# A change to a kernel

A Trainium2 kernel in Tile. Each change is traced through the code before it is run; then its result is given, and at the end why.

## The inputs

From the reference program:

~~~python
D_MODEL = 1024
BATCH = 1
SEQ = 256
DEPTH = 2
GRID_W = 64
Q_BLOCK = 128
HEAD_DIM = 64
ROPE_THETA = 10000.0
EPS = 1e-6
NEG_INF = -1e30
A_HEADS = 8
A_KV_HEADS = 2
B_HEADS = 8
B_BRANCHES = ((128, 1), (512, 4), (2048, 16))
NUM_BUCKETS = 32
REL_MAX_DISTANCE = 1024
C_HEADS = 16
C_Q_RANK = 256
C_KV_RANK = 128
C_NOPE_DIM = 64
C_ROPE_DIM = 32
C_V_DIM = 64
D_FF = 4 * D_MODEL
A_Q_W = A_HEADS * HEAD_DIM
A_KV_W = A_KV_HEADS * HEAD_DIM
B_W = B_HEADS * HEAD_DIM
AB_IN_W = A_Q_W + 2 * A_KV_W + 3 * B_W
AB_OUT_IN = A_Q_W + B_W
C_DOWN_W = C_Q_RANK + C_KV_RANK + C_ROPE_DIM
C_QK_DIM = C_NOPE_DIM + C_ROPE_DIM
C_OUT_IN = C_HEADS * C_V_DIM
N_EVEN = (DEPTH + 1) // 2
N_ODD = DEPTH // 2
N_EVEN_2 = (DEPTH + 1) // 2
N_ODD_2 = DEPTH // 2
MIX_WIDTH = D_MODEL
HALF = MIX_WIDTH // 2
ML_HEADS = 4
ML_HD = HALF // ML_HEADS
ML_CHUNK = 64
FOX_HEADS = 8
FOX_HD = HALF // FOX_HEADS
FOX_QBLOCK = 128
SSM_HEADDIM = 64
SSM_HEADS = HALF // SSM_HEADDIM
SSM_GROUPS = 2
SSM_CONV = 4
def setup_inputs(seed=0):
    out = dict(first_inputs(seed))
    for name, value in second_inputs(seed + 1).items():
        if name != "x":
            out[name + "_2"] = value
    return out
def setup_inputs(seed=0):
    import zlib
    import numpy as np
    out = dict(_drawn_inputs(seed))
    spreads = {}
    factors = {'norm_mix_g': 7.033,
     'a_q_norm_g': 8.0,
     'a_k_norm_g': 8.0,
     'c_q_norm_g': 8.0,
     'c_kv_norm_g': 8.0,
     'ev_ml_norm_2': 8.0,
     'od_conv_b_2': 8.0,
     'od_d_skip_2': 8.0,
     'od_ssm_norm_2': 8.0,
     'od_pool_b_2': 8.0,
     'od_pool_scale_2': 3.003,
     'ffn_conv_b_2': 6.512}
    for name, (base, spread) in spreads.items():
        noise = np.random.default_rng([zlib.crc32(name.encode()), seed]).standard_normal(out[name].shape)
        drawn = base * np.exp(spread * noise) if base else spread * noise
        out[name] = __import__('jax').numpy.asarray(drawn.astype(out[name].dtype))
    for name, factor in factors.items():
        out[name] = (out[name] * factor).astype(out[name].dtype)
    return out
~~~

## The kernel

This version passes the check below. Parts that the changes do not touch are left out, as marked.

~~~python
import math
from contextlib import ExitStack
import numpy as np
import concourse.bass as bass
import concourse.tile as tile
from concourse import mybir
from concourse._compat import with_exitstack
F32 = mybir.dt.float32
F32R = mybir.dt.float32r
AF = mybir.ActivationFunctionType
ALU = mybir.AluOpType
AX = mybir.AxisListType
P = 128
S = 256
D = 1024
KT = D // P
# ... lines 17 to 19 left out
RAWS = 3
# ... lines 21 to 25 left out
    return np.concatenate([np.arange(a, b) for a, b in spans])
def _mla_q_cols(pair):
    out = []
    for h in (2 * pair, 2 * pair + 1):
# ... lines 30 to 33 left out
        rope = [x1, x2, x2, x1]
        out += [nope, *rope] if h % 2 == 0 else [*rope, nope]
    return np.concatenate(out)
def weight_plan():
    plan = []
    def xs(name, idx, cols, kts=range(KT), nk=4):
# ... lines 40 to 56 left out
    def ffn(idx):
        cc = lambda t: _cols((128 * t, 128 * t + 128), (N_FF2 + 128 * t, N_FF2 + 128 * t + 128))
        xs("ffn_w_up_2", idx, np.concatenate([cc(0), cc(1)]))
        for i in range(1, 11):
            ws("ffn_w_up_2", idx, cc(2 * i))
            ws("ffn_w_up_2", idx, cc(2 * i + 1))
            if i >= 2:
                down("ffn_w_down_2", idx, [2 * (i - 2), 2 * (i - 2) + 1])
        for d in (9, 10):
            down("ffn_w_down_2", idx, [2 * d, 2 * d + 1])
# ... lines 67 to 100 left out
def lay_weights(inputs):
    parts, sizes = [], []
    src = {}
# ... lines 104 to 115 left out
    for name, idx, kts, cols in weight_plan():
        if "|" in name:
# ... lines 118 to 120 left out
            b = np.concatenate([block("c_w_uq", 0, [0, 1], qc), block("c_w_ukv", 0, [0], kn)], axis=1)
# ... lines 122 to 124 left out
        sizes.append(b.shape[1])
    return np.concatenate(parts), sizes
def shape_tables():
    f = np.float32
    t = {}
    def angles(pos, dim):
        inv = f(10000.0) ** (-np.arange(0, dim, 2, dtype=f) / f(dim))
        return pos.astype(f)[:, None] * inv[None, :].astype(f)
    def tok(a):
        return a.reshape(2, P, -1).transpose(1, 0, 2).reshape(P, -1).astype(f)
    row, col = np.repeat(np.arange(4), 64), np.tile(np.arange(64), 4)
    ang = np.concatenate([angles(row, 32), angles(col, 32)], axis=-1)
    c, s = np.cos(ang).astype(f), np.sin(ang).astype(f)
    t["rope_ax"] = np.concatenate([tok(np.concatenate([c, c], 1)), tok(np.concatenate([-s, s], 1))], axis=1)
    ang = angles(np.arange(S), 32)
    c, s = np.cos(ang).astype(f), np.sin(ang).astype(f)
    t["rope_k"] = np.concatenate([tok(np.concatenate([c, c], 1)), tok(np.concatenate([-s, s], 1))], axis=1)
    sc = f(96.0 ** -0.5)
    rope = np.concatenate([c.T, c.T, -s.T, s.T], 0) * sc
    ones = np.full((64, S), sc, f)
    t["rope_q"] = np.concatenate([np.concatenate([ones, rope], 0), np.concatenate([rope, ones], 0)], axis=1).astype(f)
    off = np.arange(-255, 256)
    n = np.abs(off)
    nf = np.maximum(n, 1).astype(f)
# ... lines 149 to 161 stand in the diff
    t["mask_s"] = np.concatenate([np.where(i[:, None] <= i[None, :], 0, NEG).astype(f), z], 1)
    pw = np.zeros((4, S, S), f)
    tt = np.arange(S)
    for g, w in enumerate((2, 4, 8, 16)):
        for a in range(S):
# ... lines 167 to 171 left out
    t["ident"] = np.eye(P, dtype=f)
    return {k: np.ascontiguousarray(v, dtype=f) for k, v in t.items()}
class Kern:
    def __init__(self, ctx, tc, a, sizes, stop=None):
# ... lines 176 to 178 left out
        self.wraw = pool("wraw", RAWS)
# ... lines 180 to 182 left out
        self.scrp = pool("scr", 1)
        self.gb = pool("gb", 2)
        self.tn = pool("tn", 24)
        psum = bass.MemoryType.PSUM
# ... lines 187 to 189 left out
        self.dram = pool("dram", 1, space=bass.MemoryType.DRAM)
        self.bg, self.bgcost, self.marks, self.deferred = [], 0.0, set(), []
        self.sizes = sizes
        self.off = np.concatenate([[0], np.cumsum([P * n for n in sizes])]).tolist()
        self.raw, self.w = {}, {}
        self.n_dma = self.n_split = self.n_free = 0
        self.freed = set()
        self.blocks = {}
        for i, (name, idx, *_) in enumerate(weight_plan()):
# ... lines 199 to 202 left out
    def ps(self, shape, kind="s"):
        pool = {"acc": self.p_acc, "s": self.p_s, "o": self.p_o}[kind]
        return pool.tile(shape, F32, tag=kind, name=kind)
    def scr(self, shape):
        return self.scrp.tile(shape, F32, tag="s4", name="s4", bufs=3)
    def scr2(self, shape):
        return self.scrp.tile(shape, F32, tag="s2", name="s2", bufs=5)
    def tiny(self, n):
        return self.tn.tile([P, n], F32, tag="tiny", name="tiny")
# ... lines 212 to 219 stand in the diff
                out=t[:, :n], in_=self.a["weights"][self.off[i]:self.off[i + 1]].rearrange("(p n) -> p n", p=P)
            )
            self.raw[i] = t
            self.n_dma += 1
    def split_step(self):
        i = self.n_split
        n = self.sizes[i]
# ... lines 227 to 231 left out
        raw = self.raw[i]
        a, b = self.part, min(self.part + SUB, n)
        self.nc.scalar.activation(out=hi[:, a:b], in_=raw[:, a:b], func=AF.Copy)
        self.nc.vector.tensor_tensor(out=lo[:, a:b], in0=raw[:, a:b], in1=hi[:, a:b].bitcast(F32), op=ALU.subtract)
        self.part = b
        if b == n:
            del self.raw[i]
            self.part = 0
            self.n_split += 1
            self.dmas()
    def can_split(self):
        return self.n_split < min(self.n_free + RING, len(self.sizes))
    def piece(self, name, nk):
        i = self.blocks[name].pop(0)
        while self.n_split <= i:
            assert self.can_split(), (name, i, self.n_free)
            self.split_step()
        n = self.sizes[i]
# ... lines 250 to 254 left out
        while self.n_free in self.freed:
# ... lines 256 to 282 left out
    def defer(self, ns, fn):
        self.deferred.append([ns, fn])
    def flush(self):
        while self.deferred:
            self.deferred.pop(0)[1]()
    def wait(self, mark):
        while mark not in self.marks:
            yield None
    def need(self, *marks):
        for mark in marks:
            while mark not in self.marks:
# ... lines 294 to 297 left out
    def mm(self, out, lhsT, rhs, start=True, stop=True):
        self.nc.tensor.matmul(out, lhsT=lhsT, rhs=rhs, start=start, stop=stop)
    def tr(self, out, in_):
        self.nc.tensor.transpose(out, in_, self.ident)
    def mm3x(self, out, xh, xl, wh, wl, start, stop):
        self.mm(out, xh, wh, start, False)
        self.mm(out, xh, wl, False, False)
        self.mm(out, xl, wh, False, stop)
    def mm3w(self, out, xh, xl, wh, wl, start, stop):
        self.mm(out, wh, xh, start, False)
        self.mm(out, wh, xl, False, False)
        self.mm(out, wl, xh, False, stop)
    def split_from(self, hi, lo, src):
        self.nc.scalar.activation(out=hi, in_=src, func=AF.Copy)
        self.nc.vector.tensor_tensor(out=lo, in0=src, in1=hi.bitcast(F32), op=ALU.subtract)
    def xt_tile(self):
        t = self.xp.tile([P, 2, KT, S], F32R, tag="xt", name="xt")
        return t
    def unit_x(self, w, xt, ncols, npieces, post, mid=None, kind="acc"):
# ... lines 317 to 324 stand in the diff
                    pieces.append(self.piece(w, nk))
# ... lines 326 to 331 stand in the diff
                if h == 1:
                    self.free(pieces[j])
            post(h, acc)
    def unit_w(self, w, xt, post, kind="acc", nkt=KT):
        pc = self.piece(w, nkt)
        _, wh, wl = pc
        acc = self.ps([P, 2, S], kind)
        for j in range(2):
            for kt in range(nkt):
                self.mm3w(acc[:, j], xt[:, 0, kt], xt[:, 1, kt], wh[:, kt, j * P:j * P + P],
                          wl[:, kt, j * P:j * P + P], kt == 0, kt == nkt - 1)
                self.tick(3 * 109)
        self.free(pc)
        post(acc)
    def down_piece(self, acc, pc, x, h, start, stop, cs=(0, 1)):
        _, wh, wl = pc
# ... lines 348 to 354 left out
    def down_last(self, acc, pcs, xs, post, mid, start=False):
        n = len(pcs)
        for h in range(2):
            for c in range(2):
                for i in range(n):
                    if h == 1 and c == 1 and i == n - 1:
                        mid()
                    self.down_piece(acc, pcs[i], xs[i], h, start and i == 0, i == n - 1, (c,))
                post(h, c, acc[h][c])
# ... lines 364 to 383 stand in the diff
        return g
    def rms_part(self, h, g, dst):
        nc, res = self.nc, self.res
        ss = self.tiny(2)
        junk = self.scr2([P, 512])
        for c in range(2):
            nc.scalar.activation(out=junk, in_=res[:, h, c * 512:c * 512 + 512], func=AF.Square,
                                 accum_out=ss[:, c:c + 1])
        tot = self.tiny(1)
        nc.vector.tensor_tensor(out=tot, in0=ss[:, 0:1], in1=ss[:, 1:2], op=ALU.add)
        rs = self.rstd(tot, 1.0 / D, 0)
        for c in range(2):
            sl = slice(c * 512, c * 512 + 512)
            nc.vector.scalar_tensor_tensor(out=dst[:, sl], in0=res[:, h, sl], scalar=rs, in1=g[:, sl],
                                           op0=ALU.mult, op1=ALU.mult)
    def ln_part(self, h, g, b, st):
        nc, res = self.nc, self.res
        mv = self.tiny(2)
        nc.vector.bn_aggr(out=mv, in_=st)
        rs = self.rstd(mv[:, 1:2], 1.0, 1)
        for c in range(2):
            sl = slice(c * 512, c * 512 + 512)
            nc.vector.scalar_tensor_tensor(out=res[:, h, sl], in0=res[:, h, sl], scalar=mv[:, 0:1], in1=g[:, sl],
                                           op0=ALU.subtract, op1=ALU.mult)
            nc.vector.scalar_tensor_tensor(out=res[:, h, sl], in0=res[:, h, sl], scalar=rs, in1=b[:, sl],
                                           op0=ALU.mult, op1=ALU.add)
    def tr_half(self, src, xt, h, cs=(0, 1)):
        for c in cs:
            p = self.ps([P, 4, P])
            for k in range(4):
                kt = 4 * c + k
                self.tr(p[:, k], src[:, kt * P:kt * P + P])
            t = slice(h * P, h * P + P)
            self.split_from(xt[:, 0, 4 * c:4 * c + 4, t], xt[:, 1, 4 * c:4 * c + 4, t], p)
    def ffn(self, xt, part_b, gated, layer, post, mid):
        up_w, down_w = [((n + "_2") if gated else n, layer) for n in (("ffn_w_up", "ffn_w_down") if gated else ("mlp_w1", "mlp_w2"))]
        nc = self.nc
        hT = self.xp.tile([P, 4, 2, 2, S], F32R, tag="xt", name="hT")
        if gated:
            cw = self.lay.tile([P, 22, 2, 4], F32, tag="cw", name="cw")
            nc.sync.dma_start(out=cw, in_=self.a["ffn_conv"][layer].rearrange("p (t g f) -> p t g f", t=22, g=2))
            nu = 22
        else:
            nu = 16
        def up_mlp(u, p):
            r = self.lay.tile([P, 512], F32, tag="r", name="r", bufs=2)
# ... lines 430 to 450 left out
        up = up_ffn if gated else up_mlp
        slot = (lambda u: u // 2) if gated else (lambda u: u)
# ... lines 453 to 459 left out
        self.unit_x(up_w, xt, 512, 2, post0, part_b, kind="s")
# ... lines 461 to 490 left out
    def exp_rows(self, p, src, nb, hh, n, scale=1.0):
# ... lines 492 to 496 left out
    def attend(self, npairs, prep, logits, v, out, name, add=None, causal=False):
# ... lines 498 to 500 left out
        def stage_s(i, h):
            n = P if causal and h == 0 else S
            ps = self.ps([P, 2, S])
# ... lines 504 to 512 left out
            else:
                for j in range(2):
                    nb = self.tiny(1)
                    nc.vector.tensor_tensor_reduce(out=pr[:, j, :n], in0=ps[:, j, :n], in1=add(i, h, j), scale=-1.0,
                                                   scalar=3e38, op0=ALU.add, op1=ALU.min, accum_out=nb)
                    self.exp_rows(pr[:, j, :n], pr[:, j, :n], nb, j, n, scale=-1.0)
        def stage_t(i, h):
            if h == 0:
                pt[i] = self.scr([P, 2, 2, S])
            nk = 1 if causal and h == 0 else 2
            pr = pm.pop((i, h))
            ps = self.ps([P, 2, 2, P])
            for j in range(2):
                for k in range(nk):
                    self.tr(ps[:, j, k], pr[:, j, k * P:k * P + P])
            yield 2 * nk * 109
            dst = pt[i][:, :, 0:nk, h * P:h * P + P]
            if h == 0:
                nc.scalar.activation(out=dst, in_=ps[:, :, 0:nk], func=AF.Copy)
            else:
                nc.vector.tensor_copy(out=dst, in_=ps[:, :, 0:nk])
        def stage_o(i):
            t = pt.pop(i)
            o = self.ps([P, S], "o")
            if causal:
                for j in range(2):
                    self.mm(o, v(i, j, 0), t[:, j, 0], j == 0, False)
                for j in range(2):
                    self.mm(o[:, P:], v(i, j, 1), t[:, j, 1, P:], False, j == 1)
                yield 6 * 216
            else:
                for j in range(2):
                    for k in range(2):
                        self.mm(o, v(i, j, k), t[:, j, k], j + k == 0, j + k == 2)
                yield 4 * 432
# ... lines 548 to 565 stand in the diff
        src = [None, None]
        box = {}
        def post(h, c, acc):
            sl = slice(c * 512, c * 512 + 512)
            nc.vector.tensor_tensor(out=self.res[:, h, sl], in0=acc, in1=self.res[:, h, sl], op=ALU.add)
            if c == 1:
                src[h] = self.res[:, h] if in_place else self.scr([P, D])
                self.rms_part(h, g, src[h])
        def mid():
            box["xt"] = self.xt_tile()
            self.tr_half(src[0], box["xt"], 0)
        def part_b():
            self.tr_half(src[1], box["xt"], 1)
        return post, mid, part_b, box
    def close_ln(self, which, layer, last=False):
        nc = self.nc
        g = self.gain(f"{which}_g_2", layer * D)
        b = self.gain(f"{which}_b_2", layer * D)
        box = {}
        st = [self.tiny(12), self.tiny(12)]
        def post(h, c, acc):
            sl = slice(c * 512, c * 512 + 512)
            nc.vector.scalar_tensor_tensor(out=self.res[:, h, sl], in0=self.res[:, h, sl], scalar=ALPHA, in1=acc,
                                           op0=ALU.mult, op1=ALU.add)
            nc.vector.bn_stats(out=st[h][:, 6 * c:6 * c + 6], in_=self.res[:, h, sl])
            if c == 1:
                self.ln_part(h, g, b, st[h])
                if last:
                    nc.sync.dma_start(out=self.a["out"][h * P:h * P + P, :], in_=self.res[:, h])
        def mid():
            if not last:
                box["xt"] = self.xt_tile()
                self.tr_half(self.res[:, 0], box["xt"], 0)
        def part_b():
            self.tr_half(self.res[:, 1], box["xt"], 1)
        return post, mid, part_b, box
    def project(self, w, oT, order, needs, close):
        post, mid, part_b, box = close
        acc = [[self.ps([P, 512], "acc") for _ in range(2)] for _ in range(2)]
        x = lambda d: (lambda k: (oT[:, 0, order[d] * 2 + k], oT[:, 1, order[d] * 2 + k]))
        for d in range(2):
            self.need(*needs(order[d]))
            pc = self.piece(w, 2)
            for h in range(2):
                self.down_piece(acc, pc, x(d), h, d == 0, False)
            self.free(pc)
        self.need(*needs(order[2]), *needs(order[3]))
        pcs = [self.piece(w, 2), self.piece(w, 2)]
        self.down_last(acc, pcs, [x(2), x(3)], post, mid)
        return part_b, box
    def finish(self, stage):
        if self.stop == stage:
            for h in range(2):
                self.nc.sync.dma_start(out=self.a["out"][h * P:h * P + P, :], in_=self.res[:, h])
            return True
        return False
    def run(self):
        nc, a = self.nc, self.a
# ... lines 624 to 635 stand in the diff
        if self.finish("mix0"):
            return
        close = self.close_rms("norm_mix_g", D)
        with self.tc.tile_pool(name="f0", bufs=1) as self.lay:
            self.ffn(box["xt"], part_b, False, 0, close[0], close[1])
        if self.finish("mlp0"):
            return
        part_b, box = close[2:]
        with self.tc.tile_pool(name="l1", bufs=1) as self.lay:
            part_b, box = self.layer1(box["xt"], part_b)
        if self.finish("mix1"):
            return
        close = self.close_rms("final_norm_g", 0, in_place=True)
        with self.tc.tile_pool(name="f1", bufs=1) as self.lay:
            self.ffn(box["xt"], part_b, False, 1, close[0], close[1])
        if self.finish("first"):
            return
        part_b, box = close[2:]
        with self.tc.tile_pool(name="l2", bufs=1) as self.lay:
            part_b, box = self.layer2(box["xt"], part_b)
        if self.finish("mix2"):
            return
        close = self.close_ln("ln2", 0)
        with self.tc.tile_pool(name="f2", bufs=1) as self.lay:
            self.ffn(box["xt"], part_b, True, 0, close[0], close[1])
        if self.finish("ffn0"):
            return
        part_b, box = close[2:]
        with self.tc.tile_pool(name="l3", bufs=1) as self.lay:
            part_b, box = self.layer3(box["xt"], part_b)
        if self.finish("mix3"):
            return
        close = self.close_ln("ln2", 1, last=True)
        with self.tc.tile_pool(name="f3", bufs=1) as self.lay:
            self.ffn(box["xt"], part_b, True, 1, close[0], close[1])
# ... lines 671 to 704 stand in the diff
                nc.gpsimd.tensor_tensor(out=tab[:, i, s], in0=rope[:, s],
                                        in1=gq[:, i, s].unsqueeze(1).to_broadcast([P, 2, 64]), op=ALU.mult)
        qaT = L([P, 4, S], "qT", bufs=2)
        kaT = L([P, 2, 2, S], "kaT")
        va = L([P, 2, 2, 192], "va")
# ... lines 710 to 730 stand in the diff
            return t1, rs, t2
        def post_q(h, acc):
            t1, rs, t2 = normed_rope(acc.rearrange("p (n d) -> p n d", d=64), 0, h, 8, 0.125)
            nc.vector.tensor_tensor(out=t2, in0=t1, in1=rs.unsqueeze(2).to_broadcast([P, 8, 64]), op=ALU.mult)
            def go():
                p = self.ps([P, 4, P])
# ... lines 737 to 740 left out
            self.defer(4000, go)
        def post_kv(h, acc):
            t1, rs, t2 = normed_rope(acc[:, :128].rearrange("p (n d) -> p n d", d=64), 1, h, 2, 1.0)
            kk = self.scr2([P, 2, 256])
            kv = kk.rearrange("p g (e d) -> p g e d", d=64)
            nc.gpsimd.memset(kv[:, :, 1:3], 0.0)
            for e in (0, 3):
                nc.vector.tensor_tensor(out=kv[:, :, e], in0=t1, in1=rs.unsqueeze(2).to_broadcast([P, 2, 64]), op=ALU.mult)
# ... lines 749 to 751 left out
            def go():
                p = self.ps([P, 2, 2, P])
# ... lines 754 to 757 left out
                if h == 1:
                    self.marks.add("ka")
            if h == 0:
                self.defer(2000, go)
# ... lines 762 to 767 stand in the diff
        out_b = lambda i: (oT[:, 0, 4 + i], oT[:, 1, 4 + i])
        def gqa():
            yield from self.wait("ka")
            def logits(i, h, p):
                for j in range(2):
                    self.mm(p[:, j], qaT[:, i, h * P:h * P + P], kaT[:, i // 2, j])
# ... lines 774 to 797 stand in the diff
            self.unit_w(("ab_w_in", 0), xt, lambda p, i=i: nc.scalar.activation(out=qbT[:, 2 * i:2 * i + 2], in_=p, func=AF.Copy, scale=0.125))
        def post_k(p, i):
            nc.scalar.activation(out=kbT[0:64, 2 * i:2 * i + 2, 0], in_=p[0:64], func=AF.Copy)
            nc.vector.tensor_copy(out=kbT[64:128, 2 * i:2 * i + 2, 1], in_=p[64:128])
        for i in range(2):
            self.unit_w(("ab_w_in", 0), xt, lambda p, i=i: post_k(p, i))
        def post_v(h, acc):
            vv = vb[:, h].rearrange("p g (e d) -> p g e d", d=64)
            nc.scalar.activation(out=vv[:, :, 0:3:2], in_=acc.rearrange("p (g e d) -> p g e d", g=4, e=2), func=AF.Copy)
            if h == 1:
                self.marks.add("vb")
# ... lines 809 to 812 left out
    def layer1(self, xt, part_b):
        nc, a, lay = self.nc, self.a, self.lay
        L = lambda shape, name, **k: lay.tile(shape, F32, tag=name, name=name, **k)
# ... lines 816 to 828 left out
        def post(h, acc):
            ss = self.tiny(2)
            junk = self.scr2([P, 256])
            nc.scalar.activation(out=junk, in_=acc[:, 0:256], func=AF.Square, accum_out=ss[:, 0:1])
# ... lines 833 to 854 left out
        def values(h, pc):
            _, wh, wl = pc
# ... lines 857 to 874 left out
        oT = self.xt_tile()
        qT = {}
        wq = {}
        def prep(i):
            if i % 2 == 0:
                wq[i // 2] = self.piece(("c_w_uq|c_w_ukv", 0), 1)
            _, wh, wl = wq[i // 2]
            wh, wl = wh[:, 0], wl[:, 0]
            pq, pk = self.ps([P, 2, S]), self.ps([P, S])
# ... lines 884 to 898 left out
        def logits(i, h, p):
            for j in range(2):
                self.mm(p[:, j], qT[i][:, j, h * P:h * P + P], kT[:, i % 2, j])
        self.bg.append(self.attend(8, prep, logits, lambda i, j, k: v[:, k, i, 64 * j:64 * j + P],
                                   lambda i: (oT[:, 0, i], oT[:, 1, i]), "c"))
        self.ratio = 3.0
        return self.project(("c_w_out", 0), oT, [0, 1, 2, 3], lambda d: [("c", 2 * d), ("c", 2 * d + 1)], self.close_rms("norm_mlp_g", D))
    def log1p_exp(self, shape, x, name):
# ... lines 907 to 923 stand in the diff
        L = lambda shape, name, **k: lay.tile(shape, F32, tag=name, name=name, **k)
        def rows(*src):
            t = self.gb.tile([P, D], F32, tag="g", name="g")
            for i, (nm, off, n) in enumerate(src):
                self.bcast(t[:, i * 512:i * 512 + n], nm, off, n)
# ... lines 929 to 940 left out
        b_mv, b_mo = rows(("ev_b_in_2", 1024, D))
# ... lines 942 to 945 left out
        self.unit_x(("ev_w_in_2", 0), xt, 512, 2, post_mv, part_b)
        gr = L([P, 2, 16], "gr")
        gtok = self.scr2([P, 2, 2, P])
        nc.gpsimd.memset(gtok, 0.0)
        gT = self.scr2([P, 2, S])
        gs = L([P, 3, S], "gs")
        gk = L([P, 2, 3, 12], "gk")
        def post_g(h, acc):
            nc.vector.tensor_tensor(out=gr[:, h], in0=acc[:, :16], in1=b16, op=ALU.add)
            if h:
                q = self.log1p_exp([P, 2, 12], gr[:, :, 4:16], "g")
                nc.vector.scalar_tensor_tensor(out=gtok[:, :, 1, 0:12], in0=gr[:, :, 4:16], scalar=0.0, in1=q,
                                               op0=ALU.min, op1=ALU.subtract)
# ... lines 959 to 1000 left out
        st = L([P, 8, 6], "st")
        oT = self.xt_tile()
        def mlstm():
            yield from self.wait("mqk")
            yield from self.wait("gates")
            wt = {}
            def one(n):
                p = self.ps([P, 384])
                self.mm(p[:, 0:256], qk[:, n, 0:P], qk[:, 4 + n])
                self.mm(p[:, 256:384], qk[:, n, P:], qk[:, 4 + n, P:])
                m = self.ps([P, S])
                self.mm(m, self.ident[:, n:n + 1].to_broadcast([P, P]), gs[:, 2])
                yield 1080
                w = self.scr2([P, 384])
# ... lines 1015 to 1021 left out
            def two(n):
                w = wt.pop(n)
                o = self.ps([P, 2, 130], "o")
                self.mm(o[:, 0, 0:129], w[:, 0:P], mv[:, 0, n, 0:129])
                self.mm(o[:, 1, 0:129], w[:, P:256], mv[:, 0, n, 0:129], True, False)
                self.mm(o[:, 1, 0:129], w[:, 256:384], mv[:, 1, n, 0:129], False, True)
                yield 660
                d = self.tiny(2)
# ... lines 1030 to 1033 left out
                nc.vector.tensor_tensor(out=dst, in0=o[:, :, 0:P], in1=d.unsqueeze(2).to_broadcast([P, 2, P]), op=ALU.mult)
                for h in range(2):
                    nc.vector.bn_stats(out=st[:, 4 * h + n], in_=hml[:, h, n * P:n * P + P])
            for n in range(5):
                if n < 4:
                    yield from one(n)
                if n:
                    yield from two(n - 1)
# ... lines 1042 to 1050 stand in the diff
                    dst = hml[:, h, n * P:n * P + P]
                    m = 4 * h + n
                    nc.vector.tensor_scalar(out=dst, in0=dst, scalar1=mvar[:, m, 0:1], scalar2=rs[:, m:m + 1],
                                            op0=ALU.subtract, op1=ALU.mult)
                nc.vector.tensor_tensor(out=hml[:, h], in0=hml[:, h], in1=gate[:, h], op=ALU.mult)
            for x in range(8):
                yield 500
            for h in range(2):
                p = self.ps([P, 4, P])
# ... lines 1060 to 1077 left out
        b_fq, b_fk = rows(("ev_b_in_2", 2056, D))
        fT = [None, L([P, 8, S], "t8b")]
        def post_fkq(kq, b):
            def post(h, acc):
                t = self.scr([P, 8, 66])
# ... lines 1083 to 1112 left out
        def fox():
            yield from self.wait("fv")
            yield from self.wait("fqk")
# ... lines 1116 to 1126 left out
    def layer3(self, xt, part_b):
        nc, a, lay = self.nc, self.a, self.lay
        L = lambda shape, name, **k: lay.tile(shape, F32, tag=name, name=name, **k)
# ... lines 1130 to 1222 left out
        def ssd():
            yield from self.wait("dt")
# ... lines 1225 to 1231 left out
            def one(n):
                m = self.ps([P, S])
                self.mm(m, self.ident[:, n:n + 1].to_broadcast([P, P]), acs)
                yield 432
                w = wt[n] = self.scr2([P, 384])
# ... lines 1237 to 1243 left out
            yield from self.wait("x")
            o = None
            for n in range(9):
                if n < 8:
                    yield from one(n)
# ... lines 1249 to 1252 left out
                if m % 4 == 0:
                    o = self.ps([P, 2, 256], "o")
                sl, so = slice(64 * m, 64 * m + 64), slice(64 * (m % 4), 64 * (m % 4) + 64)
                self.mm(o[:, 0, so], w[:, 0:P], xd[:, 0, sl])
                self.mm(o[:, 1, so], w[:, P:256], xd[:, 0, sl], True, False)
                self.mm(o[:, 1, so], w[:, 256:384], xd[:, 1, sl], False, True)
                yield 640
                if m % 4 == 3:
                    g = m // 4
                    sg = slice(256 * g, 256 * g + 256)
                    for h in range(2):
                        v4 = lambda t: t[:, h, sg].rearrange("p (n d) -> p n d", d=64)
                        nc.gpsimd.tensor_tensor(out=v4(x), in0=v4(x),
# ... lines 1266 to 1277 stand in the diff
                yield 600
            for h in range(2):
                p = self.ps([P, 4, P])
                for k in range(4):
                    self.tr(p[:, k], y[:, h, k * P:k * P + P])
# ... lines 1283 to 1294 left out
        u = self.scr([P, 2, 512])
# ... lines 1296 to 1298 left out
        def pools():
            for i in range(2):
                p = self.ps([P, 2, S])
                for j in range(2):
                    g = 2 * i + j
                    self.mm(p[:, j], u[:, 0, g * P:g * P + P], pw0[:, g], True, False)
                    self.mm(p[:, j, P:], u[:, 1, g * P:g * P + P], pw1[:, g], False, True)
                yield 1300
                t = self.scr2([P, 2, S])
                nc.scalar.activation(out=t, in_=p, func=AF.Copy)
                for _ in range(2):
                    yield 500
                q = self.ps([P, 2, S])
# ... lines 1312 to 1333 left out
def kernel(**inputs):
# ... lines 1335 to 1346 left out
    w, sizes = lay_weights(inp)
# ... lines 1348 to 1368 left out
~~~

## The check

Each version is built for the chip and then run in the instruction-level simulator with its race detector on. The run must end, and the outputs must be finite and agree with the reference within bounds. A version can fail by a data race, a semaphore race, a deadlock, NaN or inf, wrong values, a read of memory that it has not written, or a refusal by the build. The simulator fills memory that was never written with NaN and refuses most reads of bytes that still belong to an earlier tile. Tile gives a tile its slot at its first write; tiles of one tag take their slots in the order in which the code first writes them, while other ready work may be reordered; a deadlock over slots is found when the kernel is built.

## Change 1, to the kernel above

~~~diff
--- before.py
+++ after.py
@@ -149,13 +149,13 @@
     large = 8 + (np.log(nf / f(8)) / f(math.log(128.0)) * f(8)).astype(np.int32)
     large = np.minimum(large, 15)
     bucket = np.where(off > 0, 16, 0) + np.where(n < 8, n, large)
-    oh = np.zeros((P, 512), f)
+    oh = np.zeros((32, 512), f)
     oh[bucket, np.arange(511)] = 1.0
     t["onehot"] = oh
     cnt = (n <= 64).astype(int) + (off % 4 == 0) + (off % 16 == 0)
     lnc = np.full(512, NEG, f)
     lnc[:511] = np.where(cnt > 0, np.log(np.maximum(cnt, 1)), NEG)
-    t["lncount"] = np.broadcast_to(lnc, (P, 512)).astype(f)
+    t["lncount"] = np.broadcast_to(lnc, (8, 512)).astype(f)
     i = np.arange(P)
     z = np.zeros((P, P), f)
     t["mask_q"] = np.concatenate([z, np.where(i[None, :] <= i[:, None], 0, NEG).astype(f)], 1)
@@ -212,8 +212,8 @@
     def bcast(self, out, name, off, n):
         src = self.a[name]
         self.nc.sync.dma_start(out=out, in_=bass.AP(tensor=src.tensor, offset=src.offset + off, ap=[[0, P], [1, n]]))
-    def dmas(self):
-        while self.n_dma < min(self.n_split + RAWS, len(self.sizes)):
+    def dmas(self, n=RAWS):
+        while self.n_dma < min(self.n_split + n, len(self.sizes)):
             i, n = self.n_dma, self.sizes[self.n_dma]
             t = self.wraw.tile([P, PIECE], F32, tag="raw", name="raw")
             self.nc.sync.dma_start(
@@ -317,8 +317,6 @@
         nk = KT // npieces
         pieces = []
         for h in range(2):
-            if h == 1 and mid:
-                mid()
             acc = self.ps([P, 512], kind)
             for j in range(npieces):
                 if h == 0:
@@ -326,6 +324,8 @@
                 _, wh, wl = pieces[j]
                 for k in range(nk):
                     kt = j * nk + k
+                    if mid and h == 0 and kt == KT - 2:
+                        mid()
                     self.mm3x(acc[:, :ncols], xt[:, 0, kt, h * P:h * P + P], xt[:, 1, kt, h * P:h * P + P],
                               wh[:, k], wl[:, k], kt == 0, kt == KT - 1)
                     self.tick(3 * max(ncols, 256) / 2.4)
@@ -364,20 +364,11 @@
         self.free(*pcs)
     def rstd(self, ss, scale, eps):
         nc = self.nc
-        sd, rs = self.tiny(1), self.tiny(1)
+        n = ss.shape[-1]
+        sd, rs = self.tiny(n), self.tiny(n)
         nc.scalar.activation(out=sd, in_=ss, func=AF.Sqrt, scale=scale, bias=self.eps[:, eps:eps + 1])
         nc.vector.reciprocal(out=rs, in_=sd)
         return rs
-    def rstd_dve(self, out, x, n):
-        nc = self.nc
-        I32 = mybir.dt.int32
-        y, u = out, self.tiny(n)
-        nc.vector.tensor_scalar(out=y.bitcast(I32), in0=x.bitcast(I32), scalar1=-0.5, scalar2=float(0x5F3759DF),
-                                op0=ALU.mult, op1=ALU.add)
-        for i in range(4):
-            nc.vector.tensor_tensor(out=u, in0=y, in1=y, op=ALU.mult)
-            nc.vector.scalar_tensor_tensor(out=u, in0=u, scalar=0.5, in1=x, op0=ALU.mult, op1=ALU.mult)
-            nc.vector.scalar_tensor_tensor(out=y, in0=u, scalar=1.5, in1=y, op0=ALU.subtract, op1=ALU.mult)
     def gain(self, name, off):
         g = self.gb.tile([P, D], F32, tag="g", name="g")
         self.bcast(g, name, off, D)
@@ -548,18 +539,18 @@
             hi, lo = out(i)
             self.split_from(hi, lo, o)
             self.marks.add((name, i))
-        for i in range(npairs + 1):
+        for i in range(npairs + 2):
             if i < npairs:
                 yield from prep(i)
                 yield from stage_s(i, 0)
-            if i:
-                yield from stage_t(i - 1, 1)
+            if 1 <= i <= npairs:
+                yield from stage_t(i - 1, 0)
+            if i >= 2:
+                yield from stage_o(i - 2)
             if i < npairs:
                 yield from stage_s(i, 1)
-            if i:
-                yield from stage_o(i - 1)
-            if i < npairs:
-                yield from stage_t(i, 0)
+            if 1 <= i <= npairs:
+                yield from stage_t(i - 1, 1)
     def close_rms(self, name, off, in_place=False):
         nc = self.nc
         g = self.gain(name, off)
@@ -624,12 +615,14 @@
         self.res = self.big.tile([P, 2, D], F32, name="res")
         self.ident = self.const.tile([P, P], F32, name="ident")
         self.eps = self.const.tile([P, 2], F32, name="eps")
-        for h in range(2):
-            nc.sync.dma_start(out=self.res[:, h], in_=a["x"][h * P:h * P + P, :])
-        nc.sync.dma_start(out=self.ident, in_=a["ident"])
         nc.vector.memset(self.eps[:, 0:1], 1e-6)
         nc.vector.memset(self.eps[:, 1:2], 1e-5)
+        nc.scalar.preload_act_table(AF.Sqrt)
+        nc.sync.dma_start(out=self.res[:, 0], in_=a["x"][0:P, :])
         g0 = self.gain("norm_mix_g", 0)
+        nc.sync.dma_start(out=self.ident, in_=a["ident"])
+        self.dmas(1)
+        nc.sync.dma_start(out=self.res[:, 1], in_=a["x"][P:S, :])
         self.dmas()
         with self.tc.tile_pool(name="l0", bufs=1) as self.lay:
             part_b, box = self.layer0(g0)
@@ -671,34 +664,31 @@
     def layer0(self, g0):
         nc, a, lay = self.nc, self.a, self.lay
         L = lambda shape, name, **k: lay.tile(shape, F32, tag=name, name=name, **k)
-        rb = L([32, 8], "rb")
-        oh = self.scr2([P, 512])
-        lnc = self.scr2([P, 512])
-        nc.sync.dma_start(out=rb, in_=a["rel_bias"])
-        nc.sync.dma_start(out=oh, in_=a["onehot"])
-        nc.sync.dma_start(out=lnc, in_=a["lncount"])
-        rope = self.scr2([P, 2, 2, 64])
+        xt = self.xt_tile()
+        xs = [self.scr([P, D]) for _ in range(2)]
+        for h in range(2):
+            self.rms_part(h, g0, xs[h])
+        self.tr_half(xs[0], xt, 0)
+        rope, gq = self.scr2([P, 2, 2, 64]), self.scr2([P, 2, 2, 64])
         nc.sync.dma_start(out=rope, in_=a["rope_ax"].rearrange("p (s h d) -> p s h d", s=2, h=2))
-        gq = self.scr2([P, 2, 2, 64])
         for i, nm in enumerate(("a_q_norm_g", "a_k_norm_g")):
             self.bcast(gq[:, i, 0], nm, 0, 64)
             self.bcast(gq[:, i, 1, 0:32], nm, 32, 32)
             self.bcast(gq[:, i, 1, 32:64], nm, 0, 32)
-        xt = self.xt_tile()
-        xs = [self.scr([P, D]) for _ in range(2)]
-        for h in range(2):
-            self.rms_part(h, g0, xs[h])
-            if h == 0:
-                bp = self.ps([8, 512])
-                self.mm(bp, rb, oh[:32])
-                f8 = self.scr2([8, 512])
-                nc.vector.tensor_tensor(out=f8, in0=bp, in1=lnc[:8], op=ALU.add)
-                self.tr_half(xs[0], xt, 0)
+        rb, tmp = L([32, 8], "rb"), L([32, 3, 512], "vb")
+        oh, lnc, f8 = tmp[:, 0], tmp[:8, 1], tmp[:8, 2]
+        nc.sync.dma_start(out=rb, in_=a["rel_bias"])
+        nc.sync.dma_start(out=oh, in_=a["onehot"])
+        nc.sync.dma_start(out=lnc, in_=a["lncount"])
         fd = self.dram.tile([8, 512], F32, name="fd")
         gd = self.dram.tile([8, P * 512], F32, name="gd")
-        nc.sync.dma_start(out=fd, in_=f8)
-        fda = fd[:, :]
-        nc.sync.dma_start(out=gd[:, :].rearrange("h (p j) -> h p j", p=P), in_=fda.unsqueeze(1).to_broadcast([8, P, 512]))
+        def biases():
+            p = self.ps([8, 512])
+            self.mm(p, rb, oh)
+            nc.vector.tensor_tensor(out=f8, in0=p, in1=lnc, op=ALU.add)
+            nc.sync.dma_start(out=fd, in_=f8)
+            nc.sync.dma_start(out=gd[:, :].rearrange("h (p j) -> h p j", p=P),
+                              in_=fd[:, :].unsqueeze(1).to_broadcast([8, P, 512]))
         tab = L([P, 2, 2, 2, 64], "tab")
         for i in range(2):
             for s in range(2):
@@ -710,21 +700,19 @@
         nc.gpsimd.memset(va, 0.0)
         qbT = L([P, 4, S], "qT", bufs=2)
         kbT = L([P, 4, 2, S], "kbT")
-        vb = L([P, 2, 4, 192], "vb")
         nc.gpsimd.memset(kbT, 0.0)
-        nc.gpsimd.memset(vb, 0.0)
         oT = self.xt_tile()
+        self.defer(3000, biases)
         def normed_rope(src, i, h, n, scale):
             sq, t1, t2 = (self.scr2([P, n, 64]) for _ in range(3))
-            ss, rs = self.tiny(n), self.tiny(n)
+            ss = self.tiny(n)
             nc.scalar.activation(out=sq, in_=src, func=AF.Square)
             bc = lambda x: x.unsqueeze(1).to_broadcast([P, n, x.shape[-1]])
+            nc.vector.tensor_reduce(out=ss, in_=sq, axis=AX.X, op=ALU.add)
+            rs = self.rstd(ss, 1.0 / 64, 0)
             nc.vector.tensor_tensor(out=t1, in0=src, in1=bc(tab[:, i, 0, h]), op=ALU.mult)
             nc.vector.tensor_tensor(out=t2[:, :, 0:32], in0=src[:, :, 32:64], in1=bc(tab[:, i, 1, h, 0:32]), op=ALU.mult)
             nc.vector.tensor_tensor(out=t2[:, :, 32:64], in0=src[:, :, 0:32], in1=bc(tab[:, i, 1, h, 32:64]), op=ALU.mult)
-            nc.vector.tensor_reduce(out=ss, in_=sq, axis=AX.X, op=ALU.add)
-            nc.vector.tensor_scalar(out=ss, in0=ss, scalar1=1.0 / 64, scalar2=1e-6, op0=ALU.mult, op1=ALU.add)
-            self.rstd_dve(rs, ss, n)
             if scale != 1.0:
                 nc.vector.tensor_scalar(out=rs, in0=rs, scalar1=scale, scalar2=None, op0=ALU.mult)
             nc.vector.tensor_tensor(out=t1, in0=t1, in1=t2, op=ALU.add)
@@ -762,6 +750,8 @@
             else:
                 self.defer(3500, go)
         self.unit_x(("ab_w_in", 0), xt, 512, 2, post_q, lambda: self.tr_half(xs[1], xt, 1))
+        vb = L([P, 2, 4, 192], "vb")
+        nc.gpsimd.memset(vb, 0.0)
         self.unit_x(("ab_w_in", 0), xt, 256, 1, post_kv)
         none = lambda i: iter(())
         out_a = lambda i: (oT[:, 0, i], oT[:, 1, i])
@@ -774,24 +764,24 @@
             yield from self.attend(4, none, logits, lambda i, j, k: va[:, k, i // 2, 64 * j:64 * j + P], out_a, "a")
         ft = {}
         def load_f(i):
-            for j in range(2):
-                t = self.scr2([P, 384])
-                g = gd[2 * i + j:2 * i + j + 1, :]
-                nc.sync.dma_start(out=t, in_=bass.AP(tensor=g.tensor, offset=g.offset + 127, ap=[[511, P], [1, 384]]))
-                ft[i, j] = t
+            t = self.scr([P, 2, 384]) if i == 2 else self.gb.tile([P, 2, 384], F32, tag="g", name="ft")
+            g = gd[2 * i:2 * i + 2, :]
+            nc.sync.dma_start(out=t, in_=bass.AP(tensor=g.tensor, offset=g.offset + 127, ap=[[511, P], [P * 512, 2], [1, 384]]))
+            ft[i] = t
         def dil():
             yield from self.wait("vb")
-            load_f(0)
             def prep(i):
-                if i:
-                    load_f(i)
+                if i == 2:
+                    load_f(3)
                 return
                 yield
             def logits(i, h, p):
                 for j in range(2):
                     self.mm(p[:, j], qbT[:, i, h * P:h * P + P], kbT[:, i, j])
-            add = lambda i, h, j: ft[i, j][:, P:P + S] if h == 0 else ft[i, j][:, 0:S]
+            add = lambda i, h, j: ft[i][:, j, P:P + S] if h == 0 else ft[i][:, j, 0:S]
             yield from self.attend(4, prep, logits, lambda i, j, k: vb[:, k, i, 64 * j:64 * j + P], out_b, "b", add=add)
+        for i in range(3):
+            load_f(i)
         self.bg += [gqa(), dil()]
         self.ratio = 0.8
         for i in range(2):
@@ -907,17 +897,19 @@
         nc = self.nc
         T = lambda n: self.lay.tile(shape, F32, tag=name + n, name=name + n)
         e, z, z2, q = T("e"), T("z"), T("z2"), T("q")
+        gp = nc.gpsimd
         nc.scalar.activation(out=e, in_=x, func=AF.Abs)
         nc.scalar.activation(out=e, in_=e, func=AF.Exp, scale=-1.0)
         nc.vector.tensor_scalar(out=z, in0=e, scalar1=2.0, scalar2=None, op0=ALU.add)
         nc.vector.reciprocal(out=z, in_=z)
-        nc.vector.tensor_tensor(out=z, in0=z, in1=e, op=ALU.mult)
-        nc.vector.tensor_tensor(out=z2, in0=z, in1=z, op=ALU.mult)
-        nc.vector.tensor_scalar(out=q, in0=z2, scalar1=1.0 / 17, scalar2=None, op0=ALU.mult)
-        for n in (15, 13, 11, 9, 7, 5, 3):
-            nc.vector.scalar_tensor_tensor(out=q, in0=q, scalar=1.0 / n, in1=z2, op0=ALU.add, op1=ALU.mult)
-        nc.vector.scalar_tensor_tensor(out=q, in0=q, scalar=1.0, in1=z, op0=ALU.add, op1=ALU.mult)
-        nc.vector.tensor_scalar(out=q, in0=q, scalar1=2.0, scalar2=None, op0=ALU.mult)
+        gp.tensor_tensor(out=z, in0=z, in1=e, op=ALU.mult)
+        gp.tensor_tensor(out=z2, in0=z, in1=z, op=ALU.mult)
+        gp.tensor_scalar(out=q, in0=z2, scalar1=1.0 / 17, scalar2=1.0 / 15, op0=ALU.mult, op1=ALU.add)
+        for n in (13, 11, 9, 7, 5, 3, 1):
+            gp.tensor_tensor(out=q, in0=q, in1=z2, op=ALU.mult)
+            gp.tensor_scalar(out=q, in0=q, scalar1=1.0 / n, scalar2=None, op0=ALU.add)
+        gp.tensor_tensor(out=q, in0=q, in1=z, op=ALU.mult)
+        gp.tensor_scalar(out=q, in0=q, scalar1=2.0, scalar2=None, op0=ALU.mult)
         return q
     def layer2(self, xt, part_b):
         nc, a, lay = self.nc, self.a, self.lay
@@ -1042,9 +1034,7 @@
             mvar = L([P, 8, 2], "mvar")
             for n in range(8):
                 nc.vector.bn_aggr(out=mvar[:, n], in_=st[:, n])
-            var, rs = self.tiny(8), self.tiny(8)
-            nc.vector.tensor_scalar(out=var, in0=mvar[:, :, 1], scalar1=1e-5, scalar2=None, op0=ALU.add)
-            self.rstd_dve(rs, var, 8)
+            rs = self.rstd(mvar[:, :, 1], 1.0, 1)
             yield from self.wait("mo")
             for h in range(2):
                 for n in range(4):
@@ -1266,12 +1256,11 @@
                                                 in1=b8[:, 2, 4 * g:4 * g + 4].unsqueeze(2).to_broadcast([P, 4, 64]), op=ALU.mult)
                         nc.vector.tensor_tensor(out=y[:, h, sg], in0=o[:, h], in1=x[:, h, sg], op=ALU.add)
                         nc.vector.tensor_tensor(out=y[:, h, sg], in0=y[:, h, sg], in1=zs[:, h, sg], op=ALU.mult)
-            ss, rs = self.tiny(2), self.tiny(2)
+            ss = self.tiny(2)
             for h in range(2):
                 junk = self.scr2([P, 512])
                 nc.scalar.activation(out=junk, in_=y[:, h], func=AF.Square, accum_out=ss[:, h:h + 1])
-            nc.vector.tensor_scalar(out=ss, in0=ss, scalar1=1.0 / 512, scalar2=1e-5, op0=ALU.mult, op1=ALU.add)
-            self.rstd_dve(rs, ss, 2)
+            rs = self.rstd(ss, 1.0 / 512, 1)
             for h in range(2):
                 nc.vector.scalar_tensor_tensor(out=y[:, h], in0=y[:, h], scalar=rs[:, h:h + 1], in1=sn, op0=ALU.mult, op1=ALU.mult)
             for _ in range(8):
~~~

### Trace

1. The hunks in order.
- Tables: `onehot` becomes [32, 512] and `lncount` becomes [8, 512].
- `dmas` gains a parameter `n`, which the loop body reassigns.
- `unit_x`: `mid()` moves to `h == 0`, `kt == 6`, inside the open group on `acc`.
- `rstd` takes width `n`; `rstd_dve` is removed.
- `attend`: the stages are reordered. This touches tags `s4` (bufs 3), `s2` (bufs 5) and PSUM kinds `s` and `o`.
- `run`: the DMAs are reordered; `preload_act_table` and `self.dmas(1)` are added.
- `layer0` head: a new tile `tmp` has tag `vb`, and `biases` is deferred.
- `normed_rope` uses `rstd`; `vb` is created and zeroed later.
- `load_f`: one tile per pair, from `gb` (tag `g`, bufs 2) or `scr`; three loads come before the background work.
- `log1p_exp` moves to GpSimd; `mlstm` and `ssd` use `rstd`.

2. Tables and `biases`. `bucket` is at most 16 + 15 = 31, inside 32 rows. `oh = tmp[:, 0]` is [32, 512]; `lnc` and `f8` are [8, 512]. `self.mm(p, rb, oh)` contracts 32 partitions into one 2 KiB bank. VectorE reads `p` from PSUM and `lnc` from SBUF, and writes `f8` at partition 0. The shapes agree.

3. `dmas`. Does the reassigned `n` change the loop? The body has `i, n = self.n_dma, self.sizes[self.n_dma]`, and the test is now `self.n_dma < min(self.n_split + n, len(self.sizes))`. Call `self.dmas(1)`: `n_split` = 0, `n_dma` = 0, n = 1, and 0 < 1 holds. Piece 0 is loaded, and n becomes `sizes[0]`, the column count of a weight block. The first `unit_x` takes 512 columns with `nk` = 4, which indicates 2048 for such a block. The second test is 1 < min(2048, len(sizes)), which holds. Each later trip again sets n to a block width, mostly of hundreds or thousands of columns, while the plan has 24 or more pieces in one gated `ffn` alone and some hundreds at most in all. As long as the blocks are that wide, the minimum is therefore `len(self.sizes)`, and this one call goes on toward the load of every piece. The `self.dmas()` after `res[:, 1]` emits nothing.

4. What those loads need. Each makes `self.wraw.tile([P, PIECE], F32, tag="raw")`, and `pool("wraw", RAWS)` has 3 slots. Pieces 0, 1 and 2 take them. Piece 3 needs the release of piece 0, whose readers are the `activation` and `tensor_tensor` in `split_step`. In the passing code `self.dmas()` at the end of `split_step` emitted load i + 3 only after the readers of piece i. That pacing is gone, and this call first writes all its `raw` tiles before any reader is emitted.

5. Is that a cycle? Splits run up to `n_free + RING` without a matmul, so by slots and data alone the loads could advance to about RING + 3 pieces. Beyond that, a split needs a freed `hi`/`lo` slot, which needs the matmuls of piece 0, which read `xt`. For `h == 0` the chain is `res[:, 0]`, `g0` and `ident`, all emitted before `self.dmas(1)`. With the moved `mid`, the group at `kt == 6` is preceded by `tr_half(xs[1], xt, 1)`, which needs `res[:, 1]`. `self.free(pieces[j])` comes at `h == 1`. The load `out=self.res[:, 1], in_=a["x"][P:S, :]` now stands after all weight loads of `self.dmas(1)` on `nc.sync`, and so do `rope`, `gq`, `rb`, `oh`, `lnc`, `fd`, `gd`, the `ft` loads and every later gain.
- If the sync stream keeps code order, the load of piece RING + 3 waits on matmuls that wait on `res[:, 1]`, which stands behind it: a cycle.
- Tile holds code order among first writes of one tag and, where no order is pinned, may move other ready work ahead. The `res[:, 1]` load is ready at once and belongs to another tag, so it can pass the waiting loads unless the order on `nc.sync` is pinned.
- The cycle is thus certain only under kept order. The Trainium skill does not say how far the scheduler looks past loads that wait for slots.

6. What remains if the loads are passed. Splits are no longer tied to loads in emission, since `self.raw[i]` already exists for each piece that this call loads; their order is unchanged and `del self.raw[i]` still finds its key. Values stay right. Every later sync DMA must overtake a backlog of waiting `raw` loads, each one placed only after a release.

7. Moved `mid`. It writes `xt[..., 128:256]` while `h == 0` reads `xt[..., 0:128]`. The transposes go to a separate tile `self.ps([P, 4, P])`, hence another bank, so the written-bits of `acc` stay intact. In `ffn` the call has `kind="s"`: `acc` holds one `s` slot while `tr_half` takes two more in turn, which needs at least two slots. `one` in `mlstm` holds `p` and `m` together, so two exist.

8. Tag `vb`. `tmp` is 6144 bytes per partition and `vb` is 2·4·192·4 = 6144 bytes. `memset(vb)` is emitted after the first `unit_x`, and `biases` runs after a 3000 ns deferral counted in ticks of 640 ns, apparently near `kt` = 4 of `h == 0`; the countdown lines are left out. `biases` needs nothing from `vb`, so `tmp` is released first. `load_f` must follow `biases` in emission, and it comes after two `unit_x` calls.

9. `load_f`. The last offset is 127 + 511·127 + 383 = 65407, below 65536 per head, and the second head steps 65536. Tag `g` has two slots: `g0`, then `ft[0]`, then `ft[1]` after `g0` is released. `load_f(3)` in `prep(2)` needs a released slot of tag `g`; the last reader of `ft[0]`, `stage_s(0, 1)`, is emitted at trip 0. If the gain in the closing `close_rms` is emitted before `prep(2)`, then `ft[3]` waits for a slot held by `ft[1]` or by a gain read only after attention b ends. The gain would take `ft[0]`'s slot, `ft[3]` would take `ft[1]`'s, and this closes.

10. `attend` slots. At trip i, `stage_t(i - 1, 0)` writes `pt[i - 1]` before `stage_o(i - 2)` releases `pt[i - 2]`: two `s4` tiles per stream, against one before. `ft[2]` also holds an `s4` slot until trip 2 of `dil`. With `gqa` and `dil` overlapping, demand reaches 2 + 2 + 1 = 5 against 3. With `ft[2]`, `pt_a[0]` and `pt_b[0]` live, `pt_a[1]` needs a release; `stage_o(0)` does not depend on it and can go ahead if reordered. Whether the streams overlap is decided in left-out lines. Index coverage is complete: `pm` keys are popped one trip after being set, and the last trip runs `stage_o(npairs - 1)`.

11. Arithmetic. `rstd(ss, 1/64, 0)` gives 1/sqrt(ss/64 + 1e-6), as before; the 1e-5 cases use `eps[:, 1]`. The series was q = z2/17, then (q + 1/n)·z2; the new form reaches the same polynomial and ends with (… + 1)·z·2. All GpSimd operands are SBUF tiles.

12. Weighing. No wrong value, race or unwritten read was found. The one definite defect is step 3: weight loads far beyond the three slots are emitted at once, ahead of `res[:, 1]` and the sync DMAs behind it. Its only route to failure is a slot deadlock at build, and step 10 adds a second route of the same kind. Neither is certain from the lines printed, because reordering of ready work, if no order is pinned, can dissolve both, so a pass remains quite possible. The forecast is a deadlock found at build.

Verdict before the run: it deadlocks (chance of passing: 42 in 100).

### Result

The version deadlocked.

~~~text
DeadlockException: Deadlock detected!
Tile raw_108 (needed by I-109, InstDMACopy from kernel.py::219) is waiting for a slot of tag 'raw' (without tag= or offset=, a tile's tag is its name) of pool 'wraw' (bufs=3); all of that tag's slots are held by raw_102, raw_104, raw_106.
If the tiles on a line above must be live at the same time, raise bufs= for their tag or give some of them another tag.
  line 1354, in kernel: with _tile.TileContext(nc) as tc:
~~~

## Trying a fix

Step 3 of the trace names the fault: `i, n = ...` overwrites the limit `n`. It explains line 219's load I-109: `raw_108` is waiting while `raw_102`, `raw_104` and `raw_106` hold all three `raw` slots. The limit needs its own name.

~~~diff
--- before.py
+++ after.py
@@ -213,6 +213,6 @@
         src = self.a[name]
         self.nc.sync.dma_start(out=out, in_=bass.AP(tensor=src.tensor, offset=src.offset + off, ap=[[0, P], [1, n]]))
-    def dmas(self, n=RAWS):
-        while self.n_dma < min(self.n_split + n, len(self.sizes)):
+    def dmas(self, ahead=RAWS):
+        while self.n_dma < min(self.n_split + ahead, len(self.sizes)):
             i, n = self.n_dma, self.sizes[self.n_dma]
             t = self.wraw.tile([P, PIECE], F32, tag="raw", name="raw")
~~~

`self.dmas(1)` now emits piece 0 alone, and the next call emits pieces 1 and 2 after `res[:, 1]`. Later loads again follow a split, so three `raw` slots suffice. The repair needs no further memory. A hidden slot deadlock remains possible: `ft[2]` and the `pt` tiles share three `s4` slots, and gains share tag `g` with `ft`. Both appear to drain in order if the two attention streams run one after the other, so a pass is likelier. Chance of passing: 77 in 100.

The patched version passed the check.

The patched version passed the check, which confirms the rebound `n` as the fault; it was not run on a chip. The patch cures the fault for the check and gives up no part of the change. The `s4` and `g` waits feared in the forecast did not deadlock the build. That the two attention streams run one after the other was a guess at left-out lines, and the pass does not confirm it.

## Why change 1 failed

The rule comes from the message: tag `raw` has `bufs=3`, and a further tile waits until a slot is released. Before the change the body rebound `n` too, but the test used the constant `RAWS`. So load i + 3 was emitted only after `split_step` had emitted the readers of piece i. The message does not name what held those readers up, and the chain of step 5 to `out=self.res[:, 1]` stays a guess.

On a chip. The build stops while the instructions are being ordered, so no program exists and nothing reaches a chip.

The trace in hindsight. Step 3 decided it by running the loop with the rebound `n`; step 4 named tag `raw` and its 3 slots, as the message does. The first run settles step 5's doubt: reordering did not dissolve the wait, though the message does not confirm `res[:, 1]` or RING + 3. The patched version keeps `attend` and `load_f` as changed and passes, so neither step 10's second route over `s4` nor the waits of step 9 on tag `g` deadlock this build. Step 3's "every piece" rested on left-out block sizes, and steps 8 and 10 on left-out scheduling lines.

To carry over. When a constant in a prefetch loop's bound becomes a parameter, check that the loop body does not rebind that name, and run the second trip by hand. Then count the loads emitted ahead of their readers against the tag's `bufs`.
